# A change to a kernel

A Trainium2 kernel in Tile for eight cores. Each change is traced through the code before it is run; then its result is given, and at the end why.

## The inputs

From the reference program:

~~~python
D_MODEL = 1024
BATCH = 1
SEQ = 512
DEPTH = 2
N_MIXERS = 2
N_RET = (DEPTH + 1) // 2
N_LRU = DEPTH // 2
RET_HEADS = D_MODEL // 256
RET_DK = 256
RET_DV = 2 * RET_DK
RET_QK_W = RET_HEADS * RET_DK
RET_V_W = RET_HEADS * RET_DV
RET_CHUNK = 128
ROPE_BASE = 10000.0
LRU_WIDTH = 1536
LRU_BLOCK = 256
LRU_BLOCKS = LRU_WIDTH // LRU_BLOCK
LRU_CONV = 4
LRU_C = 8.0
D_FF = ((8 * D_MODEL // 3 + 255) // 256) * 256
NORM_EPS = 1e-6
kernel_name = "hybrid_retention_rglru_sandwich"
_drawn_inputs = setup_float32
def setup_float32(seed: int = 0) -> dict:
    key = jax.random.key(0)
    ks = jax.random.split(key, 16)
    f32 = jnp.float32
    def normal(k, shape, fan_in):
        return jax.random.normal(k, shape, f32) * (fan_in ** -0.5)
    x = jax.random.normal(ks[0], (BATCH, SEQ, D_MODEL), f32)
    ret_w_in = normal(ks[1], (N_RET, D_MODEL, 2 * RET_QK_W + 2 * RET_V_W), D_MODEL)
    ret_w_out = normal(ks[2], (N_RET, RET_V_W, D_MODEL), RET_V_W)
    lru_w_in = normal(ks[3], (N_LRU, D_MODEL, 2 * LRU_WIDTH), D_MODEL)
    lru_conv_w = normal(ks[4], (N_LRU, LRU_CONV, LRU_WIDTH), LRU_CONV)
    lru_conv_b = 0.01 * jax.random.normal(ks[5], (N_LRU, LRU_WIDTH), f32)
    lru_gate_w = normal(ks[6], (N_LRU, 2, LRU_BLOCKS, LRU_BLOCK, LRU_BLOCK), LRU_BLOCK)
    lru_gate_b = 0.01 * jax.random.normal(ks[7], (N_LRU, 2, LRU_BLOCKS, LRU_BLOCK), f32)
    a0 = jax.random.uniform(ks[8], (N_LRU, LRU_WIDTH), f32, minval=0.9, maxval=0.999)
    lru_a_param = jnp.log(a0) - jnp.log1p(-a0)
    lru_w_out = normal(ks[9], (N_LRU, LRU_WIDTH, D_MODEL), LRU_WIDTH)
    norm_g = 1.0 + 0.02 * jax.random.normal(ks[10], (DEPTH, 4, D_MODEL), f32)
    ffn_w_in = normal(ks[11], (DEPTH, D_MODEL, 2 * D_FF), D_MODEL)
    ffn_w_out = normal(ks[12], (DEPTH, D_FF, D_MODEL), D_FF)
    return {"x": x, "ret_w_in": ret_w_in, "ret_w_out": ret_w_out,
            "lru_w_in": lru_w_in, "lru_conv_w": lru_conv_w, "lru_conv_b": lru_conv_b,
            "lru_gate_w": lru_gate_w, "lru_gate_b": lru_gate_b, "lru_a_param": lru_a_param,
            "lru_w_out": lru_w_out, "norm_g": norm_g,
            "ffn_w_in": ffn_w_in, "ffn_w_out": ffn_w_out}
def setup_float32(seed=0):
    import zlib
    import numpy as np
    out = dict(_drawn_inputs(seed))
    spreads = {}
    factors = {'lru_gate_b': 22.854}
    for name, (base, spread) in spreads.items():
        noise = np.random.default_rng([zlib.crc32(name.encode()), seed]).standard_normal(out[name].shape)
        drawn = base * np.exp(spread * noise) if base else spread * noise
        out[name] = __import__('jax').numpy.asarray(drawn.astype(out[name].dtype))
    for name, factor in factors.items():
        out[name] = (out[name] * factor).astype(out[name].dtype)
    return out
def setup_inputs():
    return {k: jnp.asarray(v).astype(jnp.bfloat16) for k, v in setup_float32(0).items()}
~~~

## The kernel

This version passes the check below. Parts that the changes do not touch are left out, as marked.

~~~python
import math
import numpy as np
import ml_dtypes
import concourse.bass as bass
from concourse import mybir
from concourse.libnrt import PhysicalAddress, get_dma_mask_from_physical, logical_to_physical_core_id
BF = mybir.dt.bfloat16
F32 = mybir.dt.float32
ACT = mybir.ActivationFunctionType
ALU = mybir.AluOpType
EPS = 1e-6
D = 1024
# ... lines 13 to 21 left out
def p2p(tc, cc, plan):
    for arm in tc.SwitchCoreId([mybir.EngineType.Pool]):
        me = arm.logical % 8
        src = arm.pa.phys
        items = plan(me)
        legal = []
        for (r, dst, s, ne, sem) in items:
            pd = phys_of(arm, r)
            legal.append((pd, get_dma_mask_from_physical(src, pd) if pd != src else 0xFFFF))
        taken, masks = 0, [0] * len(items)
        for i in sorted(range(len(items)), key=lambda i: bin(legal[i][1]).count("1")):
            free = [e for e in range(16) if (legal[i][1] & ~taken) >> e & 1]
            if len(items) <= 4 and items[i][3] < 4:
                rot = (me % 4) * items[i][3] % len(free)
                free = free[rot:] + free[:rot]
            free = free[: items[i][3]]
            assert len(free) == items[i][3]
            masks[i] = sum(1 << e for e in free)
            taken |= masks[i]
        ts = []
        for i, (r, dst, s, ne, sem) in enumerate(items):
            pa = PhysicalAddress.from_phys(legal[i][0])
            ts.append(bass.RemoteDMATransfer(
                dma_engine_mask=masks[i], src=s,
                dst=bass.Dst(dst, rid=pa.rid, pnc=pa.pnc, write_sem=sem.sem)))
        if ts:
            cc.remote_dma_fused(ts)
# ... lines 49 to 51 left out
    S4 = np.zeros((128, 32), np.float32)
    Bq = np.zeros((128, 128), np.float32)
# ... lines 54 to 69 left out
        F, H, fo = (3 * f + 1) // 2, 1 + 3 * (f // 2), f % 2
# ... lines 71 to 80 left out
        for c, row in col.items():
# ... lines 82 to 108 left out
        self.ops, self.bufs = {}, bufs
        self.tiles = {k: [] for k in bufs}
    def op(self, name, eng, dur, fn=None, deps=(), alloc=()):
        assert name not in self.ops
        self.ops[name] = (eng, dur, fn, tuple(deps), tuple(alloc))
        return name
# ... lines 115 to 118 left out
    def run(self, free, fill=None):
# ... lines 120 to 160 left out
                prev = self.tiles["pout"][-2] if len(self.tiles["pout"]) >= 2 else ()
                reps = int(gap * 0.6 / 0.133)
                if reps and all(r in end for r in prev):
                    self.tiles["pout"].append(())
# ... lines 165 to 173 left out
def kernel(tc, ins, outs):
# ... lines 175 to 182 left out
    V, S, G = nc.vector, nc.scalar, nc.gpsimd
    last = {}
    def mm(*a, **k):
        i = nc.tensor.matmul(*a, **k)
        last["pe"] = i
        return i
    def dma(gate=False, **k):
        i = nc.sync.dma_start(**k)
        if gate and "pe" in last:
            tc.add_manual_dep(i.ins, last.get("gate", last["pe"]).ins.name,
                              mybir.DependencyInfo(mybir.DependencyClass.Sync, mybir.DependencyReason.DATA), reason="pace")
        return i
    def bc(ap, n, pos):
        sh = list(ap.shape)
        sh.insert(pos, n)
        return ap.unsqueeze(pos).to_broadcast(sh)
    with tc.sbuf_pool(name="wp", bufs=1) as wp, tc.sbuf_pool(name="sp", bufs=1) as sp, \
# ... lines 200 to 202 left out
        def big(shape=(128, 512), dt=F32):
            return pa_.tile(list(shape), dt, name="pbig", tag="pbig")
        def misc(shape, dt=F32):
            return pm_.tile(shape, dt, name="pmisc", tag="pmisc")
        def stat(shape):
            return pm_.tile(shape, F32, name="pstat", tag="pstat")
        fin = [sp.tile([128, 8, 256], BF, name=f"fin{c}") for c in range(2)]
# ... lines 210 to 250 left out
        wf = [None, None]
# ... lines 252 to 259 left out
        def ffn_tail(l):
            wi, _, wt = wf[l]
            G.tensor_copy(wt[:, :, 0:64], wi[:, :, 640:704])
            G.tensor_copy(wt[:, :, 64:128], wi[:, :, 1344:1408])
# ... lines 264 to 276 left out
        lru = {}
        def lru_pieces():
            wlru = wp.tile([128, 12 * 1024], BF, name="wlru", tag="W1")
            wu = wlru[:, 0:4096].rearrange("p (k c) -> p k c", k=8)
            wy = wlru[:, 4096:7168].rearrange("p (k c) -> p k c", k=8)
            wlo = wlru[:, 7168:10240].rearrange("p (k c) -> p k c", k=3)
            wgF = wlru[:, 10240:11264].rearrange("p (g k c) -> p g k c", g=2, k=2)
            wgH = wlru[:, 11264:11776].rearrange("p (g k c) -> p g k c", g=2, k=2)
# ... lines 285 to 287 left out
            lo = ins["lru_w_out"][0]
# ... lines 289 to 307 left out
        gpost = sp.tile([128, 256], BF, name="gpost")
# ... lines 309 to 316 left out
        def pump(gen, n=1):
            for _ in range(n):
                next(gen, None)
        kT_o = sp.tile([128, 2, 256], BF, name="kT_o")
        v_o = sp.tile([128, 2, 512], BF, name="v_o")
        rsb = [[sp.tile([128, D], BF, name=f"rs{b}{c}") for c in range(2)] for b in range(2)]
        hTa = [[sp.tile([128, 4, 8, 32], BF, name=f"hTa{b}{c}") for c in range(2)] for b in range(2)]
        halo = [sp.tile([128, 8, 3], BF, name=f"halo{c}") for c in range(2)]
        cin = [sp.tile([128, 3], F32, name=f"cin{c}") for c in range(2)]
        dummy = [sp.tile([128, 6], BF, name=f"dummy{c}") for c in range(2)]
        onesD = sp.tile([128, 128], BF, name="onesD")
# ... lines 328 to 332 left out
        c16 = sp.tile([128, 1], F32, name="c16")
        G.memset(c16[:], 1.0)
        epsc = sp.tile([128, 1], F32, name="epsc")
# ... lines 336 to 339 left out
        ident = tabA[:, 0:128]
        S4 = tabA[:, 128:160]
# ... lines 342 to 344 left out
        Bq = tabC[:, 514:642]
        Lm = tabB[:, 768:1280].rearrange("p (q c) -> p q c", q=4)
        def rsqrt(src, n, name):
            y = tp.tile([128, n], F32, name=f"ny{n}", bufs=4)
            S.activation(y[:], src, ACT.Ln, bias=epsc[:])
            S.activation(y[:], y[:], ACT.Exp, scale=-0.5)
            return y
        with tc.collective(replica_groups=[list(range(8))], shared_outs=[t[:] for t in shared], sems=24) as cc:
            sems = list(cc.sems)
            new_sem = lambda: sems.pop(0)
            W0 = chain(ffn_in_pieces(0), ffn_out_pieces(0))
            W1 = chain(lru_pieces())
            hT0 = sp.tile([128, 8, 256], BF, name="hT0", tag="h0")
            gT = sp.tile([128, 64], F32, name="gT")
            rst = [None, None]
            nrst = [tp.tile([128, 1], F32, name="nrst") for c in range(2)]
            ss2 = tp.tile([128, 2], F32, name="ss")
            ss = [ss2[:, c:c + 1] for c in range(2)]
            def fill(n, w=None):
                w = big() if w is None else w
                for _ in range(n):
                    nc.tensor.matmul(w[:], onesD[:], wfill[:, 0:w.shape[1]], start=True, stop=True)
# ... lines 367 to 377 left out
            def xstat(c):
                junk = tp.tile([128, D], BF, name="junk", tag="part")
# ... lines 380 to 397 left out
            def proj_fm(w, nc_=1):
                ps = big((128, 2, 256))
# ... lines 400 to 418 left out
            for c in range(2):
                dg = tp.tile([128, 128], F32, name="dg", tag="hs")
# ... lines 421 to 429 left out
            s = new_sem()
            p2p(tc, cc, lambda me: [((me + 4) % 8, kT_o[:], kT[:], 8, s)])
            def proj_tm(w, c):
                ps = big()
# ... lines 434 to 437 left out
            for c in range(2):
                ps = proj_tm(wv, c)
                last["gate"] = S.activation(v[:, c, :], ps[:], ACT.Identity, scale=rst[c])
            s2 = new_sem()
# ... lines 442 to 449 left out
            def gproj(c):
                ps = proj_tm(wg, c)
# ... lines 452 to 458 left out
            cc.wait_inc(s, 8, acquire=[kT_o[:]], expected_ns=2500)
            P1 = sp.tile([128, 2, 256], BF, name="P1", tag="P1")
            P2 = sp.tile([128, 2, 128], BF, name="P2")
            srcs = [(kT, 0), (kT_o, 0), (kT, 1), (kT_o, 1)]
            for i in (0, 1, 2, 3):
                kt, c = srcs[i]
                n = 256 if i < 2 else 128
                ps = big((128, n))
                for m in range(2):
                    mm(ps[:], kt[:, m, 128 * c:128 * c + 128], qT[:, m, 256 - n:256], start=(m == 0), stop=(m == 1))
                dst = P1[:, i, :] if i < 2 else P2[:, i - 2, :]
                off = 256 * i if i < 2 else 512 + 128 * (i - 2)
                V.tensor_tensor(dst, ps[:], tabB[:, off:off + n], ALU.mult)
            cc.wait_inc(s2, 8, acquire=[v_o[:]], expected_ns=2500)
            def av(c, sgf=None):
# ... lines 474 to 482 left out
                st = tp.tile([128, 6], F32, name="bst")
# ... lines 484 to 496 left out
            def out_proj(lhs, w, nk, dst, klast=128, scale=None):
                pt = tp.tile([128, D], BF, name="part")
                for lo, n in ((0, 512), (512, 256), (768, 256)):
                    ps = po_.tile([128, n], F32, name="pout", tag="pout")
                    for k in range(nk):
                        kk = klast if k == nk - 1 else 128
                        mm(ps[:], lhs(k)[0:kk], w(k)[0:kk, lo:lo + n], start=(k == 0), stop=(k == nk - 1))
                    if lo == 512:
                        if scale is None:
                            V.tensor_copy(pt[:, lo:lo + n], ps[:])
                        else:
                            V.tensor_scalar(pt[:, lo:lo + n], ps[:], scale, None, ALU.mult)
                    elif scale is None:
                        last["rs"] = S.copy(pt[:, lo:lo + n], ps[:])
                    else:
                        last["rs"] = S.activation(pt[:, lo:lo + n], ps[:], ACT.Identity, scale=scale)
                    if lo == 0:
                        yield
                s = new_sem()
                p2p(tc, cc, lambda me: [((me // 4) * 4 + j, dst[32 * (me % 4):32 * (me % 4) + 32, :],
                                         pt[32 * j:32 * j + 32, :], 4, s) for j in range(4)])
                rs_sem.append(s)
                yield
            rs_sem = []
            def finish_attn(c, og, rr):
                pt = misc([128, 4, 128], BF)
                for i in range(4):
                    nc.tensor.transpose(pt[:, i, :], og[:, 128 * i:128 * i + 128], ident)
                ogT = tp.tile([128, 4, 128], BF, name="ogT", tag="xg")
# ... lines 526 to 613 stand in the diff
                V.tensor_scalar(hb[:], prm[:, 20:26], -1.0, None, ALU.mult)
                V.tensor_scalar(nsp[:], prm[:, 26:29], -1.0, 0.0, ALU.mult, ALU.max)
                V.tensor_tensor(nsp[:], nsp[:], ab[:], ALU.add)
                V.tensor_scalar(nsp[:], nsp[:], -8.0, None, ALU.mult)
            upre = [sp.tile([128, 4, 131], BF, name=f"upre{c}") for c in range(2)]
# ... lines 619 to 629 stand in the diff
                        mm(t["m"][:, k, :], rs[:, 128 * k:128 * k + 128], S4, start=True, stop=True)
                def sq():
                    t["sq"] = tp.tile([128, 8, 32], BF, name="sq")
                    S.activation(t["sq"][:], t["m"], ACT.Square)
                def mg():
                    t["mg"] = tp.tile([128, 8, 32], F32, name="mg")
                    V.tensor_tensor(t["mg"][:], t["m"], bc(gT[:, g1:g1 + 8], 32, 2), ALU.mult)
# ... lines 637 to 642 left out
                def ln():
                    t["r"] = tp.tile([128, 32], F32, name="ny32", bufs=4)
                    S.activation(t["r"][:], t["st"][:], ACT.Ln, bias=epsc[:])
                def ex():
                    S.activation(t["r"][:], t["r"][:], ACT.Exp, scale=-0.5)
                def mr():
                    V.tensor_tensor(t["mg"][:], t["mg"][:], bc(t["r"][:], 8, 1), ALU.mult)
                def xn():
                    x = sp.tile([128, 8, 32], F32, name=f"xn{b}{c}", tag=f"xn{b}{c}")
                    V.tensor_tensor(x[:], t["mg"][:], xres[c], ALU.add)
                    xres[c] = x[:]
                def sq2():
                    t["sq2"] = tp.tile([128, 8, 32], BF, name="sq2")
                    S.activation(t["sq2"][:], xres[c], ACT.Square)
                def xg():
                    t["xg"] = tp.tile([128, 8, 32], F32, name="xg")
                    V.tensor_tensor(t["xg"][:], xres[c], bc(gT[:, g2:g2 + 8], 32, 2), ALU.mult)
                def hs():
                    h = tp.tile([128, 8, 32], BF, name="hs")
                    last["gate"] = V.tensor_tensor(h[:], t["xg"][:], bc(t["r"][:], 8, 1), ALU.mult)
                    s = new_sem()
                    p2p(tc, cc, lambda me: [((me // 4) * 4 + j, dst[:, me % 4], h[:], 4, s) for j in range(4)])
                    ag_wait[c] = [(s, 16, dst)]
                    if with_halo:
                        hh = tp.tile([128, 8, 3], BF, name="hh")
                        V.tensor_copy(hh[:], h[:, :, 29:32])
                        sh = new_sem()
# ... lines 670 to 675 stand in the diff
                o(P + "mg", "DVE", 0.34, mg, [P + "sq"])
                o(P + "st", "PE", 0.2, stats("sq"), [P + "sq"], [("pstat", [P + "ln"])])
                o(P + "ln", "ACT", 0.17, ln, [P + "st"])
                o(P + "ex", "ACT", 0.12, ex, [P + "ln"])
                o(P + "mr", "DVE", 0.34, mr, [P + "mg", P + "ex"])
                o(P + "xn", "DVE", 0.34, xn, [P + "mr"])
                o(P + "sq2", "ACT", 0.31, sq2, [P + "xn"])
                o(P + "xg", "DVE", 0.34, xg, [P + "xn"])
                o(P + "st2", "PE", 0.2, stats("sq2"), [P + "sq2"], [("pstat", [P + "ln2"])])
# ... lines 685 to 692 stand in the diff
                        if i == 0:
                            t["pt"] = tp.tile([128, D], BF, name="part")
                        t[i] = po_.tile([128, n], F32, name="pout", tag="pout")
                        for k in range(nk):
                            kk = klast if k == nk - 1 else 128
                            mm(t[i][:], lhs(k)[0:kk], w(k)[0:kk, lo:lo + n], start=(k == 0), stop=(k == nk - 1))
                    return go
                def cps(i, lo, n, f):
                    def go():
                        ins_ = f(t["pt"][:, lo:lo + n], t[i][:])
                        if i == 2:
                            last["gate"] = ins_
                            s = new_sem()
# ... lines 706 to 726 stand in the diff
                h = tp.tile(lt3, F32, name=f"lh{c}", bufs=1)
                if c == 0:
                    y = tp.tile(lt3, F32, name="ly0", bufs=1)
                    er, ei = [tp.tile(lt3, F32, name="ez", tag="th") for g in range(2)]
                    swb, ib, ys = [tp.tile(lt3, BF, name=f"lb{i}", bufs=1) for i in range(3)]
                    er, ei, swb, ib, ys = er[:], ei[:], swb[:], ib[:], ys[:]
                else:
# ... lines 734 to 736 left out
                    ys1 = sp.tile(lt3, BF, name="ys1", tag="P1")
                    er, ei, swb, ib, ys = e2[:, 0], e2[:, 1], b2[:, 0], b2[:, 1], ys1[:]
                def u(hh):
                    def go():
                        if hh == 0:
                            gathered(c)
                        t["pu", hh] = big((128, 2, 128))
# ... lines 744 to 759 stand in the diff
                    else:
                        ht = tp.tile([128, 4, 3], F32, name="ht")
                        V.tensor_scalar(ht[:], upre[0][:, :, 128:131], m01[:, 1:2], None, ALU.mult)
                        V.scalar_tensor_tensor(up[:, :, 0:3], t["ph"][:], m01[:, 0:1], ht[:], ALU.mult, ALU.add)
                def conv(hh):
                    def go():
                        pc = t["pc", hh] = big((128, 2, 128))
                        for i in range(2):
                            ii = 2 * hh + i
                            for j in range(4):
                                mm(pc[:, i, :], dgc[:, 4 * ii + j, :], up[:, ii, j:j + 128], start=(j == 0), stop=False)
                            mm(pc[:, i, :], prow[:], bc(sel[:, 16 + ii], 128, 1), start=False, stop=True)
                    return go
                def ub(hh):
                    def go():
                        if "ub" not in t:
                            t["ub"] = tp.tile([128, 4, 128], BF, name="ub")
                        (S.copy if hh == 0 else V.tensor_copy)(t["ub"][:, 2 * hh:2 * hh + 2, :], t["pc", hh][:])
                    return go
                def gate(g):
                    def go():
                        pz = t["pz", g] = big((128, 3, 128))
                        for m in range(3):
# ... lines 783 to 791 stand in the diff
                    return lambda: S.activation(e, t["pz", g][:], ACT.Exp, scale=-1.0)
                def sg2(e):
                    return lambda: S.activation(e, e, ACT.Ln, bias=c16[:])
                def sg3(d_, e):
                    return lambda: S.activation(d_, e, ACT.Exp, scale=-1.0)
                def av_():
                    for m in range(3):
                        S.activation(a[:, m, :], er[:, m, :], ACT.Exp, scale=nsp[:, m:m + 1])
                def h1(m):
                    ini = 0.0 if c == 0 else carry["i"][:, m:m + 1]
                    return V.tensor_tensor_scan(h[:, m, :], a[:, m, :], swb[:, m, :], ini, ALU.mult, ALU.add)
                def he():
                    hend = tp.tile([128, 3], F32, name="hend")
# ... lines 805 to 815 stand in the diff
                    cc.wait_inc(t["s"], 8, acquire=[cin[c][:]], expected_ns=1400)
                    t["i2"] = tp.tile([128, 3], F32, name="i2")
                    if c == 0:
                        V.tensor_scalar(t["i2"][:], cin[c][:], m01[:, 1:2], None, ALU.mult)
                    else:
                        V.scalar_tensor_tensor(t["i2"][:], cin[c][:], m01[:, 0:1], carry["i"][:], ALU.mult, ALU.add)
# ... lines 822 to 832 left out
                    V.tensor_scalar(carry["i"][:], h[:, :, 127], m01[:, 1:2], None, ALU.mult)
                o = lambda n, *r, **k: Z.op(P + n, r[0], r[1], r[2], [P + d if d.startswith(".") is False else d[1:] for d in r[3]], **k)
                al = lambda *rd: [("pbig", [P + r for r in rd])]
                o("u0", "PE", 1.06, u(0), ["." + arrived], alloc=al("ua"))
                o("ua", "ACT", 0.27, lambda: S.copy(up[:, 0:2, 3:131], t["pu", 0][:]), ["u0"])
                o("hl", "PE", 0.85, hl, ["u0"], alloc=[("pout", [P + "hx"])])
# ... lines 839 to 846 stand in the diff
                o("r1", "ACT", 0.37, sg1(er, 0), ["zr"])
                o("r2", "ACT", 0.45, sg2(er), ["r1"])
                o("r3", "ACT", 0.42, sg3(er, er), ["r2"])
                o("a", "ACT", 0.88, av_, ["r3"])
                o("s1", "DVE", 0.47, lambda: V.scalar_tensor_tensor(er, a[:], 1.0 - 2.0 ** -24, a[:], ALU.min, ALU.mult), ["a"])
                o("s2", "ACT", 0.45, lambda: S.activation(er, er, ACT.Ln, scale=-1.0, bias=c16[:]), ["s1"])
                o("s3", "ACT", 0.42, lambda: S.activation(swb, er, ACT.Exp, scale=0.5), ["s2"])
# ... lines 854 to 867 left out
                o("y4", "ACT", 0.45, lambda: S.activation(y[:], y[:], ACT.Ln, bias=c16[:]), ["y3"])
                o("y5", "ACT", 0.42, lambda: S.activation(y[:], y[:], ACT.Exp, scale=-1.0), ["y4"])
                o("y6", "DVE", 0.47, lambda: V.tensor_tensor(ys, y[:], t["py"][:], ALU.mult), ["y5"])
                o("ci", "DVE", 0.13, ci, ["cin"])
                o("hy0", "DVE", 0.38, lambda: hy(0), ["ci"])
                o("hy1", "DVE", 0.6, lambda: hy(1), ["hy0", "y6"])
                o("hy2", "DVE", 0.8, lambda: hy(2), ["hy1"])
# ... lines 875 to 883 stand in the diff
                    def go():
                        if j == i == 0:
                            gathered(c)
                            t["act"] = tp.tile([128, 6, 128], BF, name="act")
                        n, m = len(tiles), tiles[i]
                        if i == 0:
                            t["g", j], t["u", j] = big((128, n, 128)), big((128, n, 128))
# ... lines 891 to 894 left out
                        t["dst", j] = t["act"][:, tiles[0]:tiles[0] + n, :]
                        t["shape", j] = [128, n, 128]
                    return go
                def tail():
# ... lines 899 to 903 left out
                def e1(j):
                    def go():
                        sh = t["shape", j]
                        e = tp.tile([128] + sh[1:], F32, name="eg", tag="E")
                        t["e", j] = e[0:sh[0]]
                        S.activation(t["e", j], t["gv", j], ACT.Exp, scale=-1.0)
                    return go
                names = []
                for j, tiles in enumerate(((0, 1), (2, 3), (4,), None)):
                    q = f"{P}{j}"
# ... lines 914 to 920 stand in the diff
                            Z.op(q + z, "PE", 1.06, mms(j, tiles, i), pre,
                                 [("pbig", [q + "e1", q + "m1"]), ("pbig", [q + "m2"])] if i == 0 else [])
                            pre = [q + z]
                    Z.op(q + "e1", "ACT", 0.12 + 0.08 * n, e1(j), [q + "g"], [("E", [q + "m2"])])
                    Z.op(q + "e2", "ACT", 0.2 + 0.08 * n, lambda j=j: S.activation(t["e", j], t["e", j], ACT.Ln, bias=c16[0:t["shape", j][0]]), [q + "e1"])
                    Z.op(q + "e3", "ACT", 0.12 + 0.1 * n, lambda j=j: S.activation(t["e", j], t["e", j], ACT.Exp, scale=-1.0), [q + "e2"])
# ... lines 927 to 978 stand in the diff
            sg1 = gproj(1)
            adv(A0)
            A1 = finish_attn(1, *av(1, sg1))
            adv(A0)
            adv(A0)
            after_rs(W0, 2)
# ... lines 985 to 991 left out
            xres = [xT[:, :, 0:32], xT[:, :, 32:64]]
# ... lines 993 to 995 left out
            S.copy(prm[:], pv[:])
            tapcol = lambda j, i: prm[:, 2 * j + i:2 * j + i + 1] if i < 2 else prm[:, 8 + 4 * (i - 2) + j:9 + 4 * (i - 2) + j]
            ab = sp.tile([128, 3], F32, name="ab")
            S.activation(ab[:], prm[:, 26:29], ACT.Abs)
            S.activation(ab[:], ab[:], ACT.Exp, scale=-1.0)
# ... lines 1001 to 1067 stand in the diff
~~~

## The check

Each version is built for the chip and then run in the instruction-level simulator with its race detector on. The run must end, and the outputs must be finite and agree with the reference within bounds. A version can fail by a data race, a semaphore race, a deadlock, NaN or inf, wrong values, a read of memory that it has not written, or a refusal by the build. The simulator fills memory that was never written with NaN and refuses most reads of bytes that still belong to an earlier tile. Tile gives a tile its slot at its first write; tiles of one tag take their slots in the order in which the code first writes them, while other ready work may be reordered; a deadlock over slots is found when the kernel is built.

## Change 1, to the kernel above

~~~diff
--- before.py
+++ after.py
@@ -526,88 +526,16 @@
                 V.tensor_copy(ogT[:], pt[:])
                 yield
                 yield from out_proj(lambda k: ogT[:, k, :], lambda k: wro[:, k, :], 4, rsb[0][c], scale=rr[:])
-            def post(b, c, g1, g2, dst, with_halo=False):
-                rs = rsb[b % 2][c]
-                cc.wait_inc(rs_sem.pop(0), 16, acquire=[rs[:]], expected_ns=2200)
-                ps = misc([128, 256])
-                pmv = ps[:].rearrange("p (k t) -> p k t", k=8)
-                for k in range(8):
-                    mm(pmv[:, k, :], rs[:, 128 * k:128 * k + 128], S4, start=True, stop=True)
-                sq = tp.tile([128, 8, 32], BF, name="sq")
-                S.activation(sq[:], pmv, ACT.Square)
-                mg = tp.tile([128, 8, 32], F32, name="mg")
-                V.tensor_tensor(mg[:], pmv, bc(gT[:, g1:g1 + 8], 32, 2), ALU.mult)
-                yield
-                st = stat([128, 64])
-                for k in range(8):
-                    mm(st[:, 0:32], onesD[:], sq[:, k, :], start=(k == 0), stop=(k == 7))
-                r = rsqrt(st[:, 0:32], 32, "p")
-                V.tensor_tensor(mg[:], mg[:], bc(r[:], 8, 1), ALU.mult)
-                xn = sp.tile([128, 8, 32], F32, name=f"xn{b}{c}", tag=f"xn{b}{c}")
-                V.tensor_tensor(xn[:], mg[:], xres[c], ALU.add)
-                xres[c] = xn[:]
-                sq2 = tp.tile([128, 8, 32], BF, name="sq2")
-                S.activation(sq2[:], xn[:], ACT.Square)
-                xg = tp.tile([128, 8, 32], F32, name="xg")
-                V.tensor_tensor(xg[:], xn[:], bc(gT[:, g2:g2 + 8], 32, 2), ALU.mult)
-                yield
-                for k in range(8):
-                    mm(st[:, 32:64], onesD[:], sq2[:, k, :], start=(k == 0), stop=(k == 7))
-                r2 = rsqrt(st[:, 32:64], 32, "p")
-                hs = tp.tile([128, 8, 32], BF, name="hs")
-                V.tensor_tensor(hs[:], xg[:], bc(r2[:], 8, 1), ALU.mult)
-                s = new_sem()
-                p2p(tc, cc, lambda me: [((me // 4) * 4 + j, dst[:, me % 4], hs[:], 4, s) for j in range(4)])
-                ag_wait[c] = [(s, 16, dst)]
-                if with_halo:
-                    hh = tp.tile([128, 8, 3], BF, name="hh")
-                    V.tensor_copy(hh[:], hs[:, :, 29:32])
-                    sh = new_sem()
-                    p2p(tc, cc, lambda me: [((1 - me // 4) * 4 + j, halo[c][:], hh[:], 2, sh) for j in range(4)]
-                        if me % 4 == 3 else [])
-                    ag_wait[c].append((sh, 2, halo[c]))
-                yield
             ag_wait = [None, None]
             def gathered(c):
                 s, n, t = ag_wait[c].pop(0)
                 cc.wait_inc(s, n, acquire=[t[:]], expected_ns=2200)
-            def silu_mul(dst, g, u, shape):
-                e = tp.tile([128] + shape[1:], F32, name="eg", tag="E")
-                ev = e[0:shape[0]]
-                S.activation(ev, g, ACT.Exp, scale=-1.0)
-                S.activation(ev, ev, ACT.Ln, bias=c16[0:shape[0]])
-                S.activation(ev, ev, ACT.Exp, scale=-1.0)
-                V.tensor_tensor(ev, ev, g, ALU.mult)
-                V.tensor_tensor(dst, u, ev, ALU.mult)
-            def ffn(l, c, hT, dst):
-                wi, wo, wt = wf[l]
-                gathered(c)
-                hv = lambda k: hT[:, :, k, :]
-                act = tp.tile([128, 6, 128], BF, name="act")
-                for tiles in ((0, 1), (2, 3), (4,)):
-                    n = len(tiles)
-                    pgt = big((128, n, 128))
-                    put = big((128, n, 128))
-                    for i, m in enumerate(tiles):
-                        for (d_, off) in ((pgt, 0), (put, 704)):
-                            for k in range(8):
-                                mm(d_[:, i, :], wi[:, k, off + 128 * m:off + 128 * m + 128], hv(k), start=(k == 0), stop=(k == 7))
-                        if i == n - 1:
-                            silu_mul(act[:, tiles[0]:tiles[0] + n, :], pgt[:], put[:], [128, n, 128])
-                        yield
-                ptl = big((128, 128))
-                for k in range(8):
-                    mm(ptl[:], wt[:, k, :], hv(k), start=(k == 0), stop=(k == 7))
-                silu_mul(act[0:64, 5, :], ptl[0:64, :], ptl[64:128, :], [64, 128])
-                yield
-                yield from out_proj(lambda k: act[:, k, :], wf[l][1], 6, dst, klast=64)
-            dgc = None
-            def conv_diags():
-                nonlocal dgc
-                dgc = sp.tile([128, 16, 128], BF, name="dgc", tag="dgc")
+            dgc = sp.tile([128, 16, 128], BF, name="dgc", tag="dgc")
+            def diag_ops(ready):
                 for i in range(4):
                     for j in range(4):
-                        G.tensor_scalar(dgc[:, 4 * i + j, :], ident, tapcol(j, i), None, ALU.mult)
+                        Z.op(f"dg{i}{j}", "POOL", 0.6,
+                             lambda i=i, j=j: G.tensor_scalar(dgc[:, 4 * i + j, :], ident, tapcol(j, i), None, ALU.mult), [ready])
             hb = sp.tile([128, 6], F32, name="hb")
             nsp = sp.tile([128, 3], F32, name="nsp")
             def lru_params():
@@ -619,11 +547,11 @@
             hend0 = sp.tile([128, 3], F32, name="hend0")
             zero = sp.tile([128, 1], F32, name="zero")
             G.memset(zero[:], 0.0)
-            def post_ops(P, b, c, g1, g2, dst, ready, take, with_halo=False):
+            def post_ops(P, b, c, g1, g2, dst, ready, src, with_halo=False, loads=None):
                 t = {}
                 rs = rsb[b % 2][c]
                 def w():
-                    cc.wait_inc(take(), 16, acquire=[rs[:]], expected_ns=1400)
+                    cc.wait_inc(rsd[src], 16, acquire=[rs[:]], expected_ns=1400)
                     ps = misc([128, 256])
                     t["m"] = ps[:].rearrange("p (k t) -> p k t", k=8)
                     for k in range(8):
@@ -670,6 +598,7 @@
                         p2p(tc, cc, lambda me: [((1 - me // 4) * 4 + j, halo[c][:], hh[:], 2, sh) for j in range(4)]
                             if me % 4 == 3 else [])
                         ag_wait[c].append((sh, 2, halo[c]))
+                    paced(loads)
                 o = Z.op
                 o(P + "w", "PE", 0.2, w, [ready], [("pmisc", [P + "sq", P + "mg"])])
                 o(P + "sq", "ACT", 0.27, sq, [P + "w"])
@@ -685,8 +614,12 @@
                 o(P + "ln2", "ACT", 0.17, ln, [P + "st2"])
                 o(P + "ex2", "ACT", 0.12, ex, [P + "ln2"])
                 o(P + "hs", "DVE", 0.42 if with_halo else 0.34, hs, [P + "xg", P + "ex2"])
-                o(P + "sent", None, 1.5, None, [P + "hs"])
-            def out_ops(P, lhs, w, nk, dst, deps, sent, klast=128):
+                o(P + "sent", None, 2.0, None, [P + "hs"])
+            def paced(loads):
+                if loads is not None:
+                    loads()
+                last.pop("gate", None)
+            def out_ops(P, lhs, w, nk, dst, deps, klast=128, loads=None):
                 t = {}
                 def mms(i, lo, n):
                     def go():
@@ -706,21 +639,19 @@
                             pt = t["pt"]
                             p2p(tc, cc, lambda me: [((me // 4) * 4 + j, dst[32 * (me % 4):32 * (me % 4) + 32, :],
                                                      pt[32 * j:32 * j + 32, :], 4, s) for j in range(4)])
-                            sent(s)
-                            pump(W2, 4)
-                            last.pop("gate")
+                            rsd[P] = s
+                            paced(loads)
                     return go
                 for i, (lo, n, eng, f) in enumerate(((0, 512, "ACT", S.copy), (512, 256, "DVE", V.tensor_copy),
                                                      (768, 256, "ACT", S.copy))):
                     Z.op(f"{P}o{i}", "PE", nk * n * 0.42e-3, mms(i, lo, n), deps if i == 0 else [f"{P}o{i - 1}"],
                          [("pout", [f"{P}p{i}"])])
                     Z.op(f"{P}p{i}", eng, (0.48, 0.34, 0.27)[i], cps(i, lo, n, f), [f"{P}o{i}"])
-                Z.op(P + "rs", None, 1.5, None, [f"{P}p{i}" for i in range(3)])
+                Z.op(P + "rs", None, 2.0, None, [f"{P}p{i}" for i in range(3)])
             lt3 = [128, 3, 128]
             carry = {}
-            def lru_ops(P, c, arrived):
+            def lru_ops(P, c, arrived, loads):
                 hT, dst, up = hTa[1][c], rsb[0][c], upre[c]
-                wu, wy, wgF, wgH = lru["wu"], lru["wy"], lru["wgF"], lru["wgH"]
                 hv = lambda k: hT[:, :, k, :]
                 t = {}
                 a = tp.tile(lt3, F32, name=f"la{c}", bufs=1)
@@ -744,16 +675,14 @@
                         for i in range(2):
                             for k in range(8):
                                 o = 256 * hh + 128 * i
-                                mm(t["pu", hh][:, i, :], wu[:, k, o:o + 128], hv(k), start=(k == 0), stop=(k == 7))
-                        if hh == 0 and c == 0:
-                            pump(W2, 7)
+                                mm(t["pu", hh][:, i, :], lru["wu"][:, k, o:o + 128], hv(k), start=(k == 0), stop=(k == 7))
                     return go
                 def hl():
                     gathered(c)
                     t["ph"] = po_.tile([128, 4, 3], F32, name="pout", tag="pout")
                     for i in range(4):
                         for k in range(8):
-                            mm(t["ph"][:, i, :], wu[:, k, 128 * i:128 * i + 128], halo[c][:, k, :], start=(k == 0), stop=(k == 7))
+                            mm(t["ph"][:, i, :], lru["wu"][:, k, 128 * i:128 * i + 128], halo[c][:, k, :], start=(k == 0), stop=(k == 7))
                 def hx():
                     if c == 0:
                         V.tensor_scalar(up[:, :, 0:3], t["ph"][:], m01[:, 1:2], None, ALU.mult)
@@ -783,9 +712,9 @@
                             mm(pz[:, m, :], prow[:], bc(sel[:, 20 + 3 * g + m], 128, 1), start=True, stop=False)
                             for k in range(2):
                                 if m < 2:
-                                    l, r = wgF[:, g, k, 128 * m:128 * m + 128], t["ub"][:, k, :]
+                                    l, r = lru["wgF"][:, g, k, 128 * m:128 * m + 128], t["ub"][:, k, :]
                                 else:
-                                    l, r = wgH[:, g, k, :], t["ub"][:, 2 + k, :]
+                                    l, r = lru["wgH"][:, g, k, :], t["ub"][:, 2 + k, :]
                                 mm(pz[:, m, :], l, r, start=False, stop=(k == 1))
                     return go
                 def sg1(e, g):
@@ -805,11 +734,12 @@
                     last["gate"] = V.tensor_copy(hend[:], h[:, :, 127])
                     s = t["s"] = new_sem()
                     p2p(tc, cc, lambda me: [((me + 4) % 8, cin[c][:], hend[:], 8, s)])
+                    last.pop("gate", None)
                 def ymm():
                     t["py"] = big((128, 3, 128))
                     for i in range(3):
                         for k in range(8):
-                            mm(t["py"][:, i, :], wy[:, k, 128 * i:128 * i + 128], hv(k), start=(k == 0), stop=(k == 7))
+                            mm(t["py"][:, i, :], lru["wy"][:, k, 128 * i:128 * i + 128], hv(k), start=(k == 0), stop=(k == 7))
                 def y2():
                     V.scalar_tensor_tensor(y[:], y[:], 1.0 / 0.044715, t["py"][:], ALU.add, ALU.mult)
                 def ci():
@@ -839,8 +769,8 @@
                 o("u1", "PE", 1.06, u(1), ["hl"], alloc=al("ud"))
                 o("ud", "DVE", 0.34, lambda: V.tensor_copy(up[:, 2:4, 3:131], t["pu", 1][:]), ["u1"])
                 o("hx", "DVE", 0.15 if c == 0 else 0.3, hx, ["hl"] if c == 0 else ["hl", ".R0.ud", ".R0.ua"])
-                o("c0", "PE", 0.66, conv(0), ["ua", "hx"], alloc=al("b0"))
-                o("c1", "PE", 0.66, conv(1), ["ud", "hx"], alloc=al("b1"))
+                o("c0", "PE", 0.66, conv(0), ["ua", "hx"] + [f".dg{i}{j}" for i in range(2) for j in range(4)], alloc=al("b0"))
+                o("c1", "PE", 0.66, conv(1), ["ud", "hx"] + [f".dg{i}{j}" for i in range(2, 4) for j in range(4)], alloc=al("b1"))
                 o("b0", "ACT", 0.27, ub(0), ["c0"])
                 o("b1", "DVE", 0.34, ub(1), ["c1"])
                 o("zr", "PE", 0.6, gate(0), ["b0", "b1"], alloc=al("r1"))
@@ -875,9 +805,9 @@
                 if c == 0:
                     o("cy", "DVE", 0.13, cy, ["hy2"])
                 out_ops(P, lambda k: t["hy"][:, k, :], lambda k: lru["wlo"][:, k, :], 3, dst, [P + "hy2"],
-                        lambda s: rsd.__setitem__(P, s))
+                        loads=loads)
             rsd = {}
-            def ffn_ops(P, l, c, hT, dst, arrived):
+            def ffn_ops(P, l, c, hT, dst, arrived, tail_op, loads=None):
                 hv = lambda k: hT[:, :, k, :]
                 t = {}
                 def mms(j, tiles, i):
@@ -914,7 +844,7 @@
                     n = len(tiles) if tiles else 1
                     pre = [arrived] if j == 0 else [f"{P}{j - 1}g"]
                     if tiles is None:
-                        Z.op(q + "g", "PE", 0.53, tail, pre + [P + "tail"], [("pbig", [q + "e1", q + "m1", q + "m2"])])
+                        Z.op(q + "g", "PE", 0.53, tail, pre + [tail_op], [("pbig", [q + "e1", q + "m1", q + "m2"])])
                     else:
                         for i in range(n):
                             z = "g" if i == n - 1 else "h"
@@ -927,52 +857,73 @@
                     Z.op(q + "m1", "DVE", 0.07 + 0.134 * n, lambda j=j: V.tensor_tensor(t["e", j], t["e", j], t["gv", j], ALU.mult), [q + "e3"])
                     Z.op(q + "m2", "DVE", 0.07 + 0.134 * n, lambda j=j: V.tensor_tensor(t["dst", j], t["uv", j], t["e", j], ALU.mult), [q + "m1"])
                     names.append(q + "m2")
-                out_ops(P, lambda k: t["act"][:, k, :], lambda k: wf[l][1](k), 6, dst, names, rs_sem.append, klast=64)
+                out_ops(P, lambda k: t["act"][:, k, :], lambda k: wf[l][1](k), 6, dst, names, klast=64, loads=loads)
             identF = sp.tile([128, 128], F32, name="identF")
             xq = [None, None]
-            def residual_tm(c):
-                pt = misc([128, 2, 128])
-                xv = xres[c].rearrange("p (q u) t -> p u q t", u=2)
-                tmp = tp.tile([128, 2, 4, 32], F32, name="xqt", tag="mg")
-                G.tensor_copy(tmp[:], xv)
-                for u in range(2):
-                    nc.tensor.transpose(pt[:, u, :], tmp[:, u].rearrange("p q t -> p (q t)"), identF[:])
-                t = sp.tile([128, 256], F32, name=f"xq{c}")
-                S.copy(t[:], pt[:].rearrange("p u d -> p (u d)"))
-                xq[c] = t
-            def last_post(c):
+            def resid_ops(P, c, ready, after=()):
+                t = {}
+                def a():
+                    t["t"] = tp.tile([128, 2, 4, 32], F32, name="xqt", bufs=1)
+                    G.tensor_copy(t["t"][:], xres[c].rearrange("p (q u) t -> p u q t", u=2))
+                def b():
+                    t["p"] = misc([128, 2, 128])
+                    for u in range(2):
+                        nc.tensor.transpose(t["p"][:, u, :], t["t"][:, u].rearrange("p q t -> p (q t)"), identF[:])
+                def e():
+                    xq[c] = sp.tile([128, 256], F32, name=f"xq{c}")
+                    S.copy(xq[c][:], t["p"][:].rearrange("p u d -> p (u d)"))
+                Z.op(P + "a", "POOL", 0.34, a, [ready] + list(after))
+                Z.op(P + "b", "PE", 0.45, b, [P + "a"], [("pmisc", [P + "e"])])
+                Z.op(P + "e", "ACT", 0.27, e, [P + "b"])
+            def last_ops(P, c, ready, src, resid):
+                t = {}
                 rs = rsb[1][c]
-                cc.wait_inc(rs_sem.pop(0), 16, acquire=[rs[:]], expected_ns=2200)
-                ps = misc([128, 256])
-                for q in range(4):
-                    mm(ps[:, 0:256], Lm[:, q, :], rs[:, 256 * q:256 * q + 256], start=(q == 0), stop=(q == 3))
-                junk = tp.tile([128, 256], BF, name="junk2")
-                sl = tp.tile([128, 1], F32, name="ss2")
-                S.activation(junk[:], ps[:, 0:256], ACT.Square, accum_out=sl[:])
-                t = tp.tile([128, 256], F32, name="pn")
-                V.tensor_tensor(t[:], ps[:, 0:256], gpost[:], ALU.mult)
-                yield
-                st = stat([128, 1])
-                mm(st[:], Bq, sl[:], start=True, stop=True)
-                r = rsqrt(st[:], 1, "l")
-                xo = tp.tile([128, 256], BF, name="xo")
-                V.scalar_tensor_tensor(xo[:], t[:], r[:], xq[c][:], ALU.mult, ALU.add)
-                slot = lambda me: me if c == 0 else (me + 4) % 8
-                z = slot(0)
-                s = new_sem()
-                p2p(tc, cc, lambda me: [] if me == 0 else [(0, fin[c][:, slot(me), :], xo[:], 2, s)]
-                    + [(me, dummy[c][:, 2 * i:2 * i + 2], xo[:, 0:2], n, s) for i, n in enumerate((8, 4, 2))])
-                V.tensor_copy(fin[c][:, z, :], xo[:])
-                yield
-                others = [fin[c][:, 1:8, :]] if c == 0 else [fin[c][:, 0:4, :], fin[c][:, 5:8, :]]
-                cc.wait_inc(s, 14, acquire=others + [dummy[c][:]], expected_ns=2500)
-                row = 256 * c
-                for q in range(4):
-                    eng = nc.sync if q % 2 == 0 or c == 0 else nc.scalar
-                    eng.dma_start(
-                        out=out[0, row:row + 256, 256 * q:256 * q + 256].rearrange("(r t) c -> t r c", t=32),
-                        in_=fin[c][32 * q:32 * q + 32, :, :])
-                yield
+                def w():
+                    cc.wait_inc(rsd[src], 16, acquire=[rs[:]], expected_ns=1400)
+                    t["p"] = misc([128, 256])
+                    for q in range(4):
+                        mm(t["p"][:], Lm[:, q, :], rs[:, 256 * q:256 * q + 256], start=(q == 0), stop=(q == 3))
+                def sq():
+                    junk = tp.tile([128, 256], BF, name="junk2")
+                    t["sl"] = tp.tile([128, 1], F32, name="ss2")
+                    S.activation(junk[:], t["p"][:], ACT.Square, accum_out=t["sl"][:])
+                def mg():
+                    t["t"] = tp.tile([128, 256], F32, name="pn")
+                    V.tensor_tensor(t["t"][:], t["p"][:], gpost[:], ALU.mult)
+                def st():
+                    t["st"] = stat([128, 1])
+                    mm(t["st"][:], Bq, t["sl"][:], start=True, stop=True)
+                def ln():
+                    t["r"] = tp.tile([128, 1], F32, name="nyl")
+                    S.activation(t["r"][:], t["st"][:], ACT.Ln, bias=epsc[:])
+                def ex():
+                    S.activation(t["r"][:], t["r"][:], ACT.Exp, scale=-0.5)
+                def xo():
+                    x = tp.tile([128, 256], BF, name="xo")
+                    V.scalar_tensor_tensor(x[:], t["t"][:], t["r"][:], xq[c][:], ALU.mult, ALU.add)
+                    slot = lambda me: me if c == 0 else (me + 4) % 8
+                    s = t["s"] = new_sem()
+                    p2p(tc, cc, lambda me: [] if me == 0 else [(0, fin[c][:, slot(me), :], x[:], 2, s)]
+                        + [(me, dummy[c][:, 2 * i:2 * i + 2], x[:, 0:2], n, s) for i, n in enumerate((8, 4, 2))])
+                    V.tensor_copy(fin[c][:, slot(0), :], x[:])
+                def dout():
+                    others = [fin[c][:, 1:8, :]] if c == 0 else [fin[c][:, 0:4, :], fin[c][:, 5:8, :]]
+                    cc.wait_inc(t["s"], 14, acquire=others + [dummy[c][:]], expected_ns=2500)
+                    row = 256 * c
+                    for q in range(4):
+                        eng = nc.sync if q % 2 == 0 or c == 0 else nc.scalar
+                        eng.dma_start(
+                            out=out[0, row:row + 256, 256 * q:256 * q + 256].rearrange("(r t) c -> t r c", t=32),
+                            in_=fin[c][32 * q:32 * q + 32, :, :])
+                o = Z.op
+                o(P + "w", "PE", 0.5, w, [ready], [("pmisc", [P + "sq", P + "mg"])])
+                o(P + "sq", "ACT", 0.37, sq, [P + "w"])
+                o(P + "mg", "DVE", 0.34, mg, [P + "sq"])
+                o(P + "st", "PE", 0.05, st, [P + "sq"], [("pstat", [P + "ln"])])
+                o(P + "ln", "ACT", 0.15, ln, [P + "st"])
+                o(P + "ex", "ACT", 0.1, ex, [P + "ln"])
+                o(P + "xo", "DVE", 0.6, xo, [P + "mg", P + "ex", resid + "e"])
+                o(P + "out", None, 4.0, dout, [P + "xo"])
             W2 = chain(ffn_in_pieces(1), ffn_out_pieces(1), gpost_pieces())
             adv = lambda g, n=1: [next(g, None) for _ in range(n)]
             A0 = finish_attn(0, *av(0, sg0))
@@ -1001,67 +952,28 @@
             S.activation(ab[:], ab[:], ACT.Ln, bias=c16[:])
             lru_params()
             G.tensor_copy(identF[:], ident)
+            rsd = {"A0.": rs_sem.pop(0), "A1.": rs_sem.pop(0)}
+            Z = Sched({"pbig": 4, "pout": 2, "pmisc": 1, "pstat": 1, "E": 2})
+            Z.op("arr0", None, 0.8)
+            Z.op("arr1", None, 2.5)
+            post_ops("P0.", 0, 0, 8, 16, hTa[0][0], "arr0", "A0.", loads=lambda: pump(W0, 4))
+            post_ops("P1.", 0, 1, 8, 16, hTa[0][1], "arr1", "A1.", loads=lambda: pump(W1, 8))
+            Z.op("E.tail", "POOL", 1.2, lambda: ffn_tail(0), ["P1.hs"])
+            diag_ops("P1.hs")
+            ffn_ops("E0.", 0, 0, hTa[0][0], rsb[1][0], "P0.sent", "E.tail", loads=lambda: (pump(W1, 2), pump(W2, 4)))
+            ffn_ops("E1.", 0, 1, hTa[0][1], rsb[1][1], "P1.sent", "E.tail", loads=lambda: pump(W2, 2))
+            post_ops("Q0.", 1, 0, 24, 32, hTa[1][0], "E0.rs", "E0.", True, loads=lambda: pump(W2, 2))
+            post_ops("Q1.", 1, 1, 24, 32, hTa[1][1], "E1.rs", "E1.", True)
+            lru_ops("R0.", 0, "Q0.sent", lambda: pump(W2, 4))
+            lru_ops("R1.", 1, "Q1.sent", lambda: pump(W2, 1))
+            post_ops("T0.", 2, 0, 40, 48, hTa[0][0], "R0.rs", "R0.")
+            post_ops("T1.", 2, 1, 40, 48, hTa[0][1], "R1.rs", "R1.")
+            resid_ops("X0.", 0, "T0.xn")
+            resid_ops("X1.", 1, "T1.xn", ["X0.b"])
+            Z.op("F.tail", "POOL", 1.2, lambda: ffn_tail(1), ["R0.rs"])
+            ffn_ops("F0.", 1, 0, hTa[0][0], rsb[1][0], "T0.sent", "F.tail")
+            ffn_ops("F1.", 1, 1, hTa[0][1], rsb[1][1], "T1.sent", "F.tail")
+            last_ops("U0.", 0, "F0.rs", "F0.", "X0.")
+            last_ops("U1.", 1, "F1.rs", "F1.", "X1.")
+            Z.run({"PE": 0.8, "ACT": 1.8, "DVE": 1.0}, lambda n: fill(n, po_.tile([128, 256], F32, name="pout", tag="pout")))
             order.__exit__(None, None, None)
-            P0, P1_ = post(0, 0, 8, 16, hTa[0][0]), post(0, 1, 8, 16, hTa[0][1])
-            adv(P0)
-            fill(3)
-            adv(P0)
-            fill(3)
-            adv(P0)
-            pump(W0, 4)
-            adv(P1_)
-            fill(3)
-            adv(P1_)
-            fill(4)
-            adv(P1_)
-            ffn_tail(0)
-            conv_diags()
-            F0 = ffn(0, 0, hTa[0][0], rsb[1][0])
-            F1 = ffn(0, 1, hTa[0][1], rsb[1][1])
-            for _ in range(8):
-                adv(F0)
-                pump(W1)
-            Q0 = post(1, 0, 24, 32, hTa[1][0], True)
-            adv(F1)
-            pump(W1)
-            adv(F1)
-            pump(W1)
-            adv(F1)
-            pump(W1)
-            adv(Q0)
-            adv(F1)
-            adv(Q0)
-            adv(F1, 2)
-            pump(W1)
-            adv(Q0)
-            adv(F1)
-            pump(W1, 8)
-            pump(W2, 1)
-            adv(F1)
-            Z = Sched({"pbig": 4, "pout": 2, "pmisc": 1, "pstat": 1, "E": 2})
-            with tc.manual_schedule(engines={mybir.EngineType.Activation, mybir.EngineType.DVE}):
-                Z.op("arr0", None, 0.0)
-                Z.op("arr1", None, 2.0)
-                post_ops("Q1.", 1, 1, 24, 32, hTa[1][1], "arr1", lambda: rs_sem.pop(0), True)
-                lru_ops("R0.", 0, "arr0")
-                lru_ops("R1.", 1, "Q1.sent")
-                post_ops("T0.", 2, 0, 40, 48, hTa[0][0], "R0.rs", lambda: rsd["R0."])
-                post_ops("T1.", 2, 1, 40, 48, hTa[0][1], "R1.rs", lambda: rsd["R1."])
-                Z.op("F0.tail", "POOL", 1.2, lambda: ffn_tail(1), ["R0.rs"])
-                ffn_ops("F0.", 1, 0, hTa[0][0], rsb[1][0], "T0.sent")
-                Z.op("rest", None, 11.0, None, ["T1.sent", "F0.o2"])
-                Z.run({"PE": 0.0, "ACT": 0.3, "DVE": 0.0}, lambda n: fill(n, po_.tile([128, 256], F32, name="pout", tag="pout")))
-            last.pop("gate", None)
-            F1 = ffn(1, 1, hTa[0][1], rsb[1][1])
-            U0, U1 = last_post(0), last_post(1)
-            adv(F1, 2)
-            residual_tm(0)
-            adv(F1)
-            adv(U0)
-            adv(F1)
-            adv(U0)
-            adv(F1, 3)
-            adv(U0)
-            residual_tm(1)
-            adv(F1)
-            adv(U1, 3)
~~~

### Trace

1. Hunks in order.
   - `post`, `silu_mul`, `ffn` and `conv_diags` go. `dgc` becomes a tile named up front, and 16 POOL ops `dg{i}{j}` write it.
   - `post_ops` takes `src` and `loads`, and waits on `rsd[src]`. `sent` and `rs` go from 1.5 to 2.0.
   - `out_ops` stores `rsd[P] = s` and calls `paced(loads)`.
   - `lru_ops` looks up `lru["wu"]` and its fellows inside its closures, drops `pump(W2, 7)`, and makes `c0`/`c1` depend on the diagonals.
   - `ffn_ops` takes `tail_op`.
   - `resid_ops` and `last_ops` replace `residual_tm` and `last_post`; tags `xqt` (bufs=1) and `nyl` are new, in PSUM `pmisc` and `pstat`.
   - The tail of the kernel becomes one `Z`; `order.__exit__` now follows `Z.run`, and the inner `manual_schedule` is gone.

2. Are the names resolvable? `o` strips the leading dot, so `.dg00` becomes `dg00`, which `diag_ops` makes for i, j in 0..3. `c0` takes rows 0 and 1, matching `4 * ii + j` with ii = 2·0+i; `c1` takes rows 2 and 3. `"X0."` + `"e"` is made by `resid_ops`. `E.tail` and `F.tail` exist. `rsd` is rebound in the same scope before `Z.run`, so the closures see the dictionary holding A0 and A1.

3. Semaphores. `rs_sem` receives A0's and then A1's: the printed lines advance A0 three times after its start, its last step being the append; the end of A1 stands in left-out lines. `rsd = {"A0.": rs_sem.pop(0), "A1.": rs_sem.pop(0)}` keeps that order. Later keys E0, E1, R0, R1, F0 and F1 are written in `p2`, and the waiting post depends on `P + "rs"`, which depends on all three copies. So the key exists when `w` runs.
   Count: kT and v 2; A 2; P 2; E 2; Q with halo 4; cin 2; R 2; T 2; F 2; U 2. That is 22 of 24 in the printed lines, each used for one transfer and one wait. Four senders of 4 give 16; the halo gives 2; cin gives 8; the final one gives 14 (core 0 receives 7·2, and others make 8+4+2 themselves). No wait can be met by another increment.

4. `ag_wait[c]`: could Q0 overwrite P0's entry before it is popped? `E0` pops in its first matmul op, which depends on `P0.sent`; `Q0.hs` lies behind `E0.rs`. The two entries of Q0 are popped by `R0.u0` and then by `hl`, which depends on `u0`. T0's single entry is set behind `R0.rs` and popped by F0. Closed for both values of c.

5. Remote buffers used twice. A peer's `T0.hs` writes `hTa[0][0]` here, which E0 read. The peer needs R0 partials from all four members; this core's R0 needs Q0's gather, which needs this core's own E0 output, and that follows E0's reads. `rsb[0][0]`: P0 reads it, and a peer's R0 send needs this core's `Q0.hs`, behind P0. `rsb[1][0]`: a peer's F0 send needs this core's `T0.hs`, behind R0 and Q0. The same chain holds for c = 1. No second write can overtake a read.

6. Weights: are all pieces issued before use? W0 still gets `pump(W0, 4)`, now in `P0.hs`, ahead of E0, which depends on `P0.sent`. W2 gets 4+2+2+4+1 = 13 pieces, and 12 of them come by `R0.p2`. The old text gave 1+7+4 = 12 by that same place and up to 20 in all. `F.tail` depends on `R0.rs`, so it sees 12 in both versions. `gpost` is the last of the chain and must come no later than piece 13. W1 drops from 20 calls to 8+2 = 10; surplus calls are harmless in the old text because `next(gen, None)` ignores the end. The bodies of the piece generators are left out, so their lengths cannot be checked.

7. `pump(W2, 4)` runs in `E0.p2`, while E1 may still have reads of `wi` for layer 0 to emit. If both layers share a slot, the load would wait for E1's reads. Those need W0, issued at `P0.hs`, and hidden pieces ahead on the queue; W1's two pieces precede W2 in the same call. Nothing E1 needs stands behind the blocked load, so no cycle follows. The tags themselves are left out.

8. Gate. `dma(gate=True)` takes `last["gate"]`, an instruction already emitted in `hs` or in the i == 2 copy. `last.pop("gate", None)` cannot raise. The extra edges point backwards only.

9. Slots under emission order. The scheduler tracks `pbig`, `pout`, `pmisc`, `pstat` and `E`; each new PSUM use carries its readers: `X.b` until `X.e`, `U.w` until `sq` and `mg`, `st` until `ln`. For `xqt`, `X1.` gets `["X0.b"]`, the last reader of the first tile, so the one buffer is free in order. For `mg`, `xg`, `sq` and `hs`, a chain reuses a tag only after its own previous post, with a whole FFN or LRU between, so two lives overlap at most; the pool's `bufs` is left out. `ny32` has four slots and each post needs two.

10. Operands. `X.a` is a GpSimd copy from SBUF `xres` to SBUF, legal as the Trainium skill's PSUM page keeps GpSimd only from PSUM. The diagonals read `ident` and `prm`, both SBUF. `X.b` transposes fp32 with fp32 `identF` into fp32 PSUM. In `last_ops`, `mg` and `sq` read one `pmisc` tile, and Tile serializes a same-bank pair of two engines within a tile, so ScalarE and VectorE do not read one bank together; that page warns that even two reads collide. `sl` and `Bq` are both fp32. `xq[c]` is written in `X.e`, and `xo` depends on it.

11. `P + "out"` has engine `None` but a function, `dout`. All printed earlier `None` ops had no function. Whether `run` calls it stands in left-out lines 165 to 173. If it did not, the outputs would never be stored; the printed lines do not say that.

12. Final transfers: c = 0 receives slots 1..7 and copies slot 0; c = 1 has slot(0) = 4 and acquires 0..3 and 5..7. Every slot of `fin` is written before the DMA. `expected_ns` only changes an estimate.

13. Space: `xqt` adds 2·4·32·4 = 1024 bytes, and `nyl` is small. The total cannot be formed.

14. Weighing. No printed line closes into a fault. The leftover risks are the piece counts and the `None` op with a function, both in unseen code. The riskiest new access is the read of `gpost` in `U.mg`, closed only by the 13th W2 piece at `R1.p2`; for the single `xqt` slot the closing line is `resid_ops("X1.", 1, "T1.xn", ["X0.b"])`. The forecast is that the version passes.

Verdict before the run: it passes the check (chance of passing: 66 in 100).

### Result

The version read memory that it had not written, or went out of bounds.

~~~text
concourse.bass_interp.WorkerFailure: Worker process crashed during simulation: 1 (exit code 1), 2 (exit code 1), 3 (exit code 1), 4 (exit code 1), 5 (exit code 1), 6 (exit code 1), 7 (exit code 1), 8 (exit code 1)
Worker 1 raised RuntimeError: Attempt to read data for sbuf tensor part_7428 (id: 159) accessed memory that's potentially conflicting with
- part_3989 (line 627, id: 127)
(The other workers' errors are in this exc
~~~

## Trying a fix

The read is of `part_7428`; line 627, counted through the hunks, belongs to the earlier `part_3989` and is `t["pt"] = tp.tile(...)` in `out_ops`. The message is cut after worker 1. `cps` fills columns 0:512, 512:768 and 768:1024 in three ops, and the call with i == 2 also sends all of `pt`. Yet `p2` depends only on `o2`, and the two `pout` slots let `o2` run once `p0` has freed one. With DVE busy, ScalarE's `p2` can be emitted before `p1`, so the send likely reads columns 512:768 while they still hold the old tile. The line is older; the single `Z` that now also schedules E0, E1 and F1 likely set the order off. The repair must put both other copies before the send. A dependency of `p2` does so for every caller; `P + "rs"` comes too late. The other printed sends write their whole source themselves or read one written in full.

~~~diff
--- before.py
+++ after.py
@@ -647,5 +647,6 @@
                     Z.op(f"{P}o{i}", "PE", nk * n * 0.42e-3, mms(i, lo, n), deps if i == 0 else [f"{P}o{i - 1}"],
                          [("pout", [f"{P}p{i}"])])
-                    Z.op(f"{P}p{i}", eng, (0.48, 0.34, 0.27)[i], cps(i, lo, n, f), [f"{P}o{i}"])
+                    Z.op(f"{P}p{i}", eng, (0.48, 0.34, 0.27)[i], cps(i, lo, n, f),
+                         [f"{P}o{i}"] + ([f"{P}p0", f"{P}p1"] if i == 2 else []))
                 Z.op(P + "rs", None, 2.0, None, [f"{P}p{i}" for i in range(3)])
             lt3 = [128, 3, 128]
~~~

With `p0` and `p1` emitted before `p2`, all 1024 columns are written in program order before the send, and Tile makes the send wait for them. `p1` needs only `o1`, which already precedes `o2`, so no cycle over the two `pout` slots arises; no tile or semaphore is added. The schedule moves a little, which could expose another missing edge or a short count of weight pieces in left-out lines. These risks are smaller than the evidence for this cause. Chance of passing: 84 in 100.

The patched version passed the check.

The run confirms that the missing order before the send was the fault; it does not show which instance failed, and the patched version was not run on a chip. The patch cures it. The `p0` edge is likely spare, since two `pout` slots already hold `o2` back for `p0`. The lines of `run` that choose the order, 120 to 160, are left out, so that `p2` was emitted before `p1` is inferred from the message and the cure. The sentence on "other printed sends" is unproven for `kT`, whose writes are left out.

## Why change 1 failed

An op of `Z` may rest only on ops that its listed deps reach, directly or through others, or that its slot waits for, and the send inside `cps` reads columns that another engine's op writes. Tile orders accesses by the program it is handed, so a copy emitted after the send is ordered after its read. On a chip peers would receive stale columns (not run). In the first kernel the same lines stood unprotected; only its schedule placed `p1` first.

The trace in hindsight. Step 3 is true but stops short: "the waiting post depends on `P + "rs"`, which depends on all three copies". That settles when `rsd[P]` is read; it was never asked what the send in `p2` reads. Step 9 went through the PSUM tags and several SBUF tags but never `part`.

Step 14's "No printed line closes into a fault" is false, since `p2` is printed with `o2` as its only dep, and the risks it calls leftover are not all in unseen code. Its remark on `gpost` also overstates: nothing printed puts `R1.p2`, whose one call brings the W2 total to 13, before `U0.mg`. U0 hangs on `F0.rs`, `X0.` and through them on R0. The patched version has the same gap, so at most the schedule covers it. Step 11's doubt falls: the patched version keeps the `None` op with `dout`, and its outputs agree. Step 6 makes the same slip in "12 of them come by `R0.p2`": `E1.p2` issues two of the 12, and no printed edge puts it before `R0.p2`, so by the listed deps `F.tail` is sure of only ten. Step 12's "Every slot of `fin` is written before the DMA" is shown for core 0 alone: on the other cores nothing printed writes any slot but `slot(0)`, and the patched version is the same. Step 1 reads as if `xqt` and `nyl` lay in PSUM; both are tiles of `tp`, in SBUF. The counts 22, 13, 20 and 14 recount correctly.

To carry over. When work moves into a scheduler that orders ops by listed dependencies, compare every byte range a closure reads, its sends included, with what it writes itself and what the ops reached through its dep list write. A later op that waits for all the writers does not protect an earlier send.
